# A change to a kernel

A Trainium2 kernel in Tile for eight cores. Each change is traced through the code before it is run; then its result is given, and at the end why.

## The inputs

From the reference program:

~~~python
D_MODEL = 1024
BATCH = 1
SEQ = 512
DEPTH = 1
NSA_HEADS = 8
NSA_KV_GROUPS = 2
NSA_HEAD_DIM = 64
CMP_LEN = 32
CMP_STRIDE = 16
CMP_HIDDEN = 256
SEL_BLOCK = 64
SEL_TOPK = 16
WINDOW = 512
MLA_HEADS = 8
MLA_NOPE = 64
MLA_ROPE = 32
MLA_V = 64
MLA_Q_RANK = 384
MLA_KV_RANK = 256
ROPE_THETA = 10000.0
D_FF = 4 * D_MODEL
Q_BLOCK = 128
EPS = 1e-6
FORCE_BONUS = 1000.0
NSA_HG = NSA_HEADS // NSA_KV_GROUPS
NSA_Q_DIM = NSA_HEADS * NSA_HEAD_DIM
NSA_KV_DIM = NSA_KV_GROUPS * NSA_HEAD_DIM
IN_SPLITS = (NSA_Q_DIM, NSA_KV_DIM, NSA_KV_DIM, NSA_KV_DIM, NSA_KV_DIM, NSA_KV_DIM, NSA_KV_DIM,
             3 * NSA_HEADS, MLA_Q_RANK, MLA_KV_RANK, MLA_ROPE, D_MODEL, D_MODEL)
IN_DIM = sum(IN_SPLITS)
kernel_name = 'hybrid_nsa_mla_gated_block'
_drawn_inputs = setup_float32
def setup_float32(seed: int = 0) -> dict:
    key = jax.random.key(0)
    ks = jax.random.split(key, 24)
    f32 = jnp.float32
    def nrm(k, shape, scale):
        return jax.random.normal(k, (DEPTH,) + shape, f32) * scale
    def gain(k, n):
        return 1.0 + 0.05 * jax.random.normal(k, (DEPTH, n), f32)
    dqk = MLA_NOPE + MLA_ROPE
    return {
        'x': jax.random.normal(ks[0], (BATCH, SEQ, D_MODEL), f32),
        'c': jax.random.normal(ks[1], (BATCH, D_MODEL), f32),
        'w_ada': nrm(ks[2], (D_MODEL, 6 * D_MODEL), 0.5 * D_MODEL ** -0.5),
        'b_ada': nrm(ks[3], (6 * D_MODEL,), 0.01),
        'g_mix': gain(ks[4], D_MODEL),
        'w_in': nrm(ks[5], (D_MODEL, IN_DIM), D_MODEL ** -0.5),
        'pe_ck': nrm(ks[6], (CMP_LEN, NSA_HEAD_DIM), 0.1),
        'w_ck1': nrm(ks[7], (CMP_LEN * NSA_HEAD_DIM, CMP_HIDDEN), (CMP_LEN * NSA_HEAD_DIM) ** -0.5),
        'w_ck2': nrm(ks[8], (CMP_HIDDEN, NSA_HEAD_DIM), CMP_HIDDEN ** -0.5),
        'pe_cv': nrm(ks[9], (CMP_LEN, NSA_HEAD_DIM), 0.1),
        'w_cv1': nrm(ks[10], (CMP_LEN * NSA_HEAD_DIM, CMP_HIDDEN), (CMP_LEN * NSA_HEAD_DIM) ** -0.5),
        'w_cv2': nrm(ks[11], (CMP_HIDDEN, NSA_HEAD_DIM), CMP_HIDDEN ** -0.5),
        'g_cq': gain(ks[12], MLA_Q_RANK),
        'w_uq': nrm(ks[13], (MLA_Q_RANK, MLA_HEADS * dqk), MLA_Q_RANK ** -0.5),
        'g_ckv': gain(ks[14], MLA_KV_RANK),
        'w_uk': nrm(ks[15], (MLA_KV_RANK, MLA_HEADS * MLA_NOPE), MLA_KV_RANK ** -0.5),
        'w_uv': nrm(ks[16], (MLA_KV_RANK, MLA_HEADS * MLA_V), MLA_KV_RANK ** -0.5),
        'w_o_nsa': nrm(ks[17], (NSA_Q_DIM, D_MODEL), NSA_Q_DIM ** -0.5),
        'w_o_mla': nrm(ks[18], (MLA_HEADS * MLA_V, D_MODEL), (MLA_HEADS * MLA_V) ** -0.5),
        'w_out': nrm(ks[19], (D_MODEL, D_MODEL), D_MODEL ** -0.5),
        'g_mlp': gain(ks[20], D_MODEL),
        'w_fc1': nrm(ks[21], (D_MODEL, D_FF), D_MODEL ** -0.5),
        'w_fc2': nrm(ks[22], (D_FF, D_MODEL), D_FF ** -0.5),
        'g_final': 1.0 + 0.05 * jax.random.normal(ks[23], (D_MODEL,), f32),
    }
def setup_float32(seed=0):
    import zlib
    import numpy as np
    out = dict(_drawn_inputs(seed))
    spreads = {}
    factors = {'b_ada': 3.367,
     'g_mix': 4.93,
     'pe_ck': 8.0,
     'w_ck1': 2.674,
     'pe_cv': 6.42,
     'g_cq': 8.0,
     'g_ckv': 8.0,
     'g_mlp': 3.844}
    for name, (base, spread) in spreads.items():
        noise = np.random.default_rng([zlib.crc32(name.encode()), seed]).standard_normal(out[name].shape)
        drawn = base * np.exp(spread * noise) if base else spread * noise
        out[name] = __import__('jax').numpy.asarray(drawn.astype(out[name].dtype))
    for name, factor in factors.items():
        out[name] = (out[name] * factor).astype(out[name].dtype)
    return out
def setup_inputs():
    return {k: jnp.asarray(v).astype(jnp.bfloat16) for k, v in setup_float32(0).items()}
~~~

## The kernel

This version passes the check below. Parts that the changes do not touch are left out, as marked.

~~~python
import numpy as np
from concourse import mybir, bass
RG = [list(range(8))]
ACT = mybir.ActivationFunctionType
ALU = mybir.AluOpType
AX = mybir.AxisListType
BF = mybir.dt.bfloat16
FH = mybir.dt.float16
F32 = mybir.dt.float32
EPS = 1e-6
BIG = 1e30
def input_shard_spec():
    a = ("core_a", "core_b", "hbm")
    b = ("core_b", "hbm")
    return {
        "c": (None, a),
        "w_ada": (None, a, None),
        "w_uq": (None, None, a),
        "w_uk": (None, None, a),
        "w_uv": (None, None, a),
        "w_ck1": (None, b, None),
        "w_cv1": (None, b, None),
# ... lines 23 to 30 left out
C_ONE, C_QM, C_SLOPE, C_VAL = 0, 8, 10, 11
NT = 12
H_MQ, H_BLK, H_FOLD, H_CE = 0, 128, 256, 320
NH = 352
# ... lines 35 to 66 left out
def kernel(tc, ins, outs):
    nc = tc.nc
    V, A, P, T, SP = nc.vector, nc.scalar, nc.gpsimd, nc.tensor, nc.sync
# ... lines 70 to 78 left out
    with tc.sbuf_pool(name="sb", bufs=1) as sb, tc.sbuf_pool(name="rot", bufs=3) as rot, tc.psum_pool(name="ps", bufs=2) as ps:
        def S(shape, dt, name):
            return sb.tile(shape, dt, name=name)
        def PT(tag, shape=(128, 512), dt=F32):
            return ps.tile(list(shape), dt, tag=tag, name=tag)
# ... lines 84 to 91 left out
        i16 = S([128, 128], FH, "i16")
# ... lines 93 to 95 left out
        A.dma_start(out=adaw[:, 0:2048], in_=ins["w_ada"][0][:, 0:2048])
        A.dma_start(out=x_sb[:, 0], in_=x_tok[:, 0])
# ... lines 98 to 104 left out
        AB = S([128, 8, 16], F32, "AB")
        AC = S([128, 8, 32], F32, "AC")
        L = S([128, 8, 512], FH, "L")
        LS = S([128, 8, 4], F32, "LS")
        KX = S([128, 2, 512], FH, "KX")
        VG = S([128, 8, 154], FH, "VG")
        HC = S([128, 8, 4, 31], FH, "HC")
        O = [S([128, 8, 256], BF, f"O{i}") for i in range(2)]
        Y = [S([128, 8, 256], BF, f"Y{i}") for i in range(2)]
        X2 = [S([128, 8, 256], BF, f"X2{i}") for i in range(2)]
        XS = S([128, 8, 4], F32, "XS")
        XF = S([128, 4, 128], BF, "XF")
        RS = [S([128, 8, 128], BF, f"RS{i}") for i in range(4)]
        OT = [S([128, 1024], BF, f"OT{i}") for i in range(4)]
# ... lines 119 to 137 left out
        ) as cc:
            sems = list(cc.sems)
            def exch(dst, src, repeat=None, rearrange=None, sizes=None):
                sm = sems.pop(0)
                inc = cc.remote_dma_broadcast_einops(dst, src, remote_sem=sm, repeat=repeat, rearrange=rearrange, sizes=sizes)
                cc.wait_inc(sm, inc, acquire=[dst])
            AG = "R p f -> S p R f"
            with tc.manual_schedule(engines={mybir.EngineType.PE, mybir.EngineType.Activation, mybir.EngineType.DVE, mybir.EngineType.SP}):
# ... lines 146 to 156 left out
                exch(AB[:], ab_mine[:], repeat=AG)
                def warm(n, src):
                    wp = PT("m")
                    for i in range(n):
                        T.matmul(wp[:], lhsT=adaw[:, 0:128], rhs=src, start=True, stop=True)
# ... lines 162 to 182 left out
                def col(lo, n):
                    return win[:, :, bass.ds(lo, n)]
                def loads(gate, *pairs, eng=SP):
                    for o_, i_ in pairs:
                        d = eng.dma_start(out=o_, in_=i_)
                        tc.add_manual_dep(d.ins, gate.ins.name, mybir.DependencyInfo(mybir.DependencyClass.Sync, mybir.DependencyReason.DATA), reason="loads behind an exchange")
# ... lines 189 to 225 left out
                def sq_act(xi, acc_, n):
                    A.activation(out=xj[:, 0, 0:n], in_=xi, func=ACT.Square, accum_out=acc_)
                def sq_dve(xi, acc_, n):
                    V.scalar_tensor_tensor(out=xj[:, 1, 0:n], in0=xi, scalar=1.0, in1=xi, op0=ALU.mult, op1=ALU.mult, accum_out=acc_)
# ... lines 230 to 240 left out
                def diag_act(o_, sc):
                    A.activation(out=o_, in_=i16[:], func=ACT.Copy, scale=sc)
                def diag_dve(o_, sc):
                    V.tensor_scalar(out=o_, in0=i16[:], scalar1=sc, scalar2=None, op0=ALU.mult)
# ... lines 245 to 247 left out
                def make_h(k):
                    xp_ = PT("ab"[k % 2])
                    for tt in range(4):
                        T.matmul(xp_[:, tt * 128:(tt + 1) * 128], lhsT=x_sb[:, tt, k * 128:(k + 1) * 128], rhs=dx[:, tt], start=True, stop=True)
                    if k % 2 == 0:
                        V.tensor_scalar(out=hT[:, k], in0=xp_[:], scalar1=Amix[:, k:k + 1], scalar2=mod[:, k:k + 1], op0=ALU.mult, op1=ALU.add)
                    else:
                        A.activation(out=hT[:, k], in_=xp_[:], func=ACT.Identity, scale=Amix[:, k:k + 1], bias=mod[:, k:k + 1])
                def proj(pt, w):
                    return [lambda k=k: T.matmul(pt, lhsT=w(k), rhs=hT[:, k], start=(k == 0), stop=(k == 7)) for k in range(8)]
                def run(*lists):
                    n = max(len(l) for l in lists)
                    pos = [0] * len(lists)
                    for i in range(n):
                        for j, l in enumerate(lists):
                            while pos[j] < len(l) and pos[j] * n < (i + 1) * len(l):
                                l[pos[j]]()
                                pos[j] += 1
# ... lines 266 to 281 left out
                A.activation(out=vmine[:, 0:130].rearrange("p (v d) -> p v d", v=2)[:, :, 0:64], in_=zv[:, 0:128].rearrange("p (v d) -> p v d", v=2), func=ACT.Copy)
                A.activation(out=vmine[:, 130:154], in_=zv[:, 128:152], func=ACT.Copy)
                exch(VG[:], vmine[:], repeat=AG)
                A.activation(out=expd[:], in_=phalf[:, 0:1], func=ACT.Exp)
                loads(
# ... lines 287 to 300 left out
                QZ = S([128, 512], FH, "QZ")
                V.tensor_scalar(out=QZ[0:64, :], in0=qk[0:64, :], scalar1=core[0:64, C_QM:C_QM + 1], scalar2=None, op0=ALU.mult)
                V.tensor_scalar(out=QZ[64:128, :], in0=qk[0:64, :], scalar1=core[64:128, C_QM:C_QM + 1], scalar2=None, op0=ALU.mult)
                bj = PT("m")
                T.matmul(bj[:], lhsT=ones16[0:1, :], rhs=jrow[:], start=True, stop=True)
                BJ = S([128, 512], F32, "BJ")
                A.activation(out=BJ[:], in_=bj[:], func=ACT.Copy, scale=core[:, C_SLOPE:C_SLOPE + 1])
                V.scalar_tensor_tensor(out=BJ[:, 384:512], in0=hc[:, H_MQ:H_MQ + 128], scalar=BIG, in1=BJ[:, 384:512], op0=ALU.mult, op1=ALU.add)
                BZ = S([128, 512], F32, "BZ")
                P.memset(BZ[:, 0:384], 0.0)
                P.tensor_scalar(out=BZ[:, 384:512], in0=hc[:, H_MQ:H_MQ + 128], scalar1=BIG, scalar2=None, op0=ALU.mult)
                cmb = S([128, 4, 31], F32, "cmb")
                P.tensor_scalar(out=cmb[:], in0=hc[:, NH:NH + 124].rearrange("p (t c) -> p t c", c=31), scalar1=BIG, scalar2=None, op0=ALU.mult)
                cej = S([128, 31], F32, "cej")
                P.tensor_scalar(out=cej[:], in0=hc[:, H_CE:H_CE + 31], scalar1=core[:, C_SLOPE:C_SLOPE + 1], scalar2=None, op0=ALU.mult)
                P.tensor_tensor(out=cmb[:], in0=cmb[:], in1=cej[:].unsqueeze(1).to_broadcast([128, 4, 31]), op=ALU.add)
                i32 = S([128, 128], F32, "i32")
                P.tensor_copy(out=i32[:], in_=i16[:])
                blk = S([128, 128], F32, "blk")
                P.tensor_copy(out=blk[:], in_=hc[:, H_BLK:H_BLK + 128])
                P.memset(wt[0:64, 0:512], -1.0)
                VM = S([128, 4, 65], FH, "VM")
                P.memset(VM[:, :, 64:65], 1.0)
                VC = S([31, 65], FH, "VC")
                P.memset(VC[:, 64:65], 1.0)
                one24 = S([128, 3, 8], F32, "one24")
                for i in range(3):
# ... lines 328 to 330 left out
                zl = PT("c")
                run(proj(zl[:], lambda k: wl[:, k, :]))
                lat = S([128, 512], FH, "lat")
                sql = S([128, 512], BF, "sql")
                A.activation(out=sql[:], in_=zl[:], func=ACT.Square)
                A.activation(out=lat[:], in_=zl[:], func=ACT.Copy, scale=gvec[:, 0:1])
                ck2 = ins["w_ck2"][0].rearrange("(s p) d -> p s d", p=128)
                cv2 = ins["w_cv2"][0].rearrange("(s p) d -> p s d", p=128)
                def branch(q, k, v, nm, bias, dve_copies, tags="aaaa", qscale=None):
                    st = {}
                    nb = S([128, 4], F32, nm + "nb")
                    js, ps_, pt = {}, {}, {}
                    def smax(qt):
                        n = (qt + 1) * 128
                        s = PT(tags[qt])
                        T.matmul(s[:, 0:n], lhsT=q[:, qt * 128:n], rhs=k(0, n), start=True, stop=True)
                        j = js[qt] = rot.tile([128, 512], F32, tag="j", name="j", bufs=4)
                        V.tensor_tensor_reduce(out=j[:, 0:n], in0=s[:, 0:n], in1=bias[:, 384 - qt * 128:512], scale=1.0, scalar=3.0e38, op0=ALU.add, op1=ALU.min, accum_out=nb[:, qt:qt + 1])
                    def sexp(qt):
                        n = (qt + 1) * 128
                        p = ps_[qt] = rot.tile([128, 512], FH, tag="p", name="p", bufs=4)
                        A.activation(out=p[:, 0:n], in_=js[qt][:, 0:n], func=ACT.Exp, scale=-1.0 if qscale is None else qscale[1][:, qt:qt + 1], bias=nb[:, qt:qt + 1])
                    def sbias(qt):
                        V.tensor_tensor(out=nb[:, qt:qt + 1], in0=nb[:, qt:qt + 1], in1=qscale[0][:, qt:qt + 1], op=ALU.mult)
                    def turn(qt):
                        n = (qt + 1) * 128
                        tp = PT("b", dt=FH)
                        for kt in range(qt + 1):
                            T.transpose(tp[:, kt * 128:(kt + 1) * 128], ps_[qt][:, kt * 128:(kt + 1) * 128], i16[:])
                        t = pt[qt] = rot.tile([128, 512], FH, tag="pt", name="pt", bufs=9)
                        if qt in dve_copies:
                            V.tensor_copy(t[:, 0:n], tp[:, 0:n])
                        else:
                            A.activation(out=t[:, 0:n], in_=tp[:, 0:n], func=ACT.Copy)
                    def pv(qt):
                        if qscale is None:
                            key, i, w = "o", qt, 4
                        else:
                            key, i, w = qt // 2, qt % 2, 2
                        if key not in st:
                            st[key] = PT("c", (128, w, 65))
                        for kt in range(qt + 1):
                            T.matmul(st[key][:, i], lhsT=pt[qt][:, kt * 128:(kt + 1) * 128], rhs=v(kt), start=(kt == 0), stop=(kt == qt))
                    def F(fn):
                        return [lambda i=i: fn(i) for i in range(4)]
                    return F(smax), F(sexp), F(turn), F(pv), F(sbias), st
                def vg(br):
                    return lambda kt: VG[:, bass.ds(pe_group + kt, 1), br * 65:br * 65 + 65].rearrange("p o d -> p (o d)")
                def norm(den, gcol, nm):
                    w = S([128, 4], F32, nm + "rw")
                    V.reciprocal(w[:], den)
                    V.tensor_tensor(out=w[:], in0=w[:], in1=gate[:, :, gcol], op=ALU.mult)
                    return w
                def add_branch(o, w, dst, qts=range(4)):
                    for qt in qts:
                        V.scalar_tensor_tensor(out=dst[:, qt, 0:64], in0=o[:, qt, 0:64], scalar=w[:, qt:qt + 1], in1=acc[:, qt], op0=ALU.mult, op1=ALU.add)
                def bc(w):
                    return w[:].unsqueeze(2).to_broadcast([128, 4, 64])
                QM = S([128, 512], FH, "QM")
                KM = S([128, 512], FH, "KM")
                o_tok = S([128, 4, 128], BF, "o_tok")
                acc = S([128, 4, 64], F32, "acc")
                gate = S([128, 4, 3], F32, "gate")
                s_max, s_exp, s_turn, s_pv, _, s_st = branch(QZ, lambda a, b: KX[:, 0, a:b], vg(0), "s", BJ, ())
                w_max, w_exp, w_turn, w_pv, _, w_st = branch(QZ, lambda a, b: KX[:, 1, a:b], vg(1), "w", BJ, ())
                rq = S([128, 4], F32, "rq")
                rqn = S([128, 4], F32, "rqn")
                m_max, m_exp, m_turn, m_pv, m_bias, m_st = branch(QM, lambda a, b: KM[:, a:b], lambda kt: VM[:, kt], "m", BZ, (0, 1), "aacc", (rq, rqn))
                zc = PT("c", (128, 248))
                zcm = [lambda k=k: T.matmul(zc[:], lhsT=wkc[:, k], rhs=hTf[:, bass.ds(pe_off + k * 512, 496)].rearrange("p (c e) -> p c e", e=16)[:, :, 0:8], start=(k == 0), stop=(k == 7)) for k in range(8)]
                s_max[0]()
                s_exp[0]()
                s_max[1]()
                zcm[0]()
                zcm[1]()
                lsp = PT("m", (128, 4))
                for tt in range(4):
                    T.matmul(lsp[:, tt:tt + 1], lhsT=sql[:, tt * 128:(tt + 1) * 128], rhs=onesb[:], start=True, stop=True)
                ls_mine = S([128, 4], F32, "ls_mine")
                V.tensor_copy(ls_mine[:], lsp[:])
                exch(LS[:], ls_mine[:], repeat=AG)
                exch(L[:], lat[:], repeat=AG)
                kab = S([128, 512], FH, "kab")
                V.tensor_tensor(out=kab[64:96, :], in0=qk[96:128, :], in1=wt[96:128, 1024:1536], op=ALU.mult)
# ... lines 415 to 424 left out
                V.tensor_scalar(out=lsum[:, 0], in0=lsum[:, 0], scalar1=96.0 / 384, scalar2=96.0 * EPS, op0=ALU.mult, op1=ALU.add)
                rk16 = S([128, 4], FH, "rk16")
                P.tensor_tensor(out=rk16[:], in0=lsum[:, 1], in1=mhalf[:, 0:4], op=ALU.pow)
                P.tensor_tensor(out=rq[:], in0=lsum[:, 0], in1=mhalf[:, 0:4], op=ALU.pow)
                P.tensor_scalar(out=rqn[:], in0=rq[:], scalar1=-1.0, scalar2=None, op0=ALU.mult)
                Fk = S([128, 248], FH, "Fk")
                Fv = S([128, 248], FH, "Fv")
                P.memset(Fk[64:128, 247:248], 0.0)
                P.memset(Fv[0:64, 247:248], 0.0)
                g_f = A.activation(out=Fk[0:64, :], in_=zc[0:64, :], func=ACT.Copy)
                A.activation(out=Fv[64:128, :], in_=zc[64:128, :], func=ACT.Copy)
                s_exp[2]()
                s_exp[3]()
# ... lines 438 to 442 left out
                    (w2c[:, 0, :, 64:128], ck2),
                    (w2c[:, 1, :, 0:64], cv2),
                )
                tg = S([128, 2, 512], BF, "tg")
                w_max[0]()
                s_turn[0]()
                w_max[1]()
                w_exp[0]()
                s_turn[1]()
                warm(2, hT[:, 0])
                hidq = PT("m", (128, 2, 2, 32))
                for kv, F in ((0, Fk), (1, Fv)):
                    for h2 in range(2):
                        for a in range(4):
                            T.matmul(hidq[:, kv, h2, 31:32], lhsT=w1c[:, kv, a, h2 * 128:(h2 + 1) * 128], rhs=pe16[:, kv * 4 + a:kv * 4 + a + 1], start=(a == 0), stop=(a == 3))
                        for a in range(4):
                            T.matmul(hidq[:, kv, h2, 0:31], lhsT=w1c[:, kv, a, h2 * 128:(h2 + 1) * 128], rhs=F[:].rearrange("p (c e) -> p c e", e=8)[:, :, 2 * a], start=(a == 0), stop=(a == 3))
                krf = PT("c")
                T.matmul(krf[64:128, :], lhsT=hc[64:128, H_FOLD:H_FOLD + 64], rhs=kab[64:128, :], start=True, stop=True)
                A.activation(out=KM[64:128, :], in_=krf[64:128, :], func=ACT.Copy)
                V.tensor_copy(uq[:, :, 96:112], uq[:, :, 80:96])
                V.tensor_copy(uq[:, :, 112:128], uq[:, :, 64:80])
                hbias = S([128, 4], F32, "hbias")
                V.tensor_copy(hbias[:], hidq[:, :, :, 31].rearrange("p k h -> p (k h)"))
                hpart = S([128, 4, 31], FH, "hpart")
                g_hid = V.tensor_tensor(out=hpart[:], in0=hidq[:, :, :, 0:31].rearrange("p k h c -> p (k h) c"), in1=hbias[:].unsqueeze(2).to_broadcast([128, 4, 31]), op=ALU.add)
                exch(HC[:], hpart[:], repeat="R p v f -> S p R v f")
                gt24 = S([128, 4, 3, 8], F32, "gt24")
                P.tensor_tensor(out=gt24[:].rearrange("p t i h -> p t (i h)"), in0=VG[:, 0:4, 130:154], in1=one24[:].rearrange("p i h -> p (i h)").unsqueeze(1).to_broadcast([128, 4, 24]), op=ALU.mult)
                s_turn[2]()
                w_exp[1]()
                loads(
                    g_hid,
                    (wg[:, :, 0, :], col(pid * 128 + 1976, 128)),
                    (wg[:, :, 1, :], col(pid * 128 + 3000, 128)),
                    (adaw[:, 2048:4096], ins["w_ada"][0][:, 2048:4096]),
                    (adaw[:, 4096:6144], ins["w_ada"][0][:, 4096:6144]),
                    (wo[0:64], ins["w_o_nsa"][0].rearrange("(s p) n -> p s n", p=64)),
                    (wo[64:128], ins["w_o_mla"][0].rearrange("(s p) n -> p s n", p=64)),
                    (xr[:], x_tok[:, :, bass.ds(pid * 128, 128)]),
                    (w1[:, 0:2], w1v[:, 0:2]),
                )
                w_max[2]()
                V.tensor_reduce(out=gate[:].rearrange("p t i -> p (t i)"), in_=gt24[:].rearrange("p t i h -> p (t i) h"), axis=AX.X, op=ALU.add)
                qp, kp = PT("a"), PT("c")
                for s in range(3):
                    T.matmul(qp[:], lhsT=uq[:, s], rhs=L[:, s], start=(s == 0), stop=(s == 2))
                V.tensor_tensor(out=QM[:], in0=qp[:], in1=wt[:, 0:512], op=ALU.mult)
                rkp = PT("m")
                for tt in range(4):
                    T.matmul(rkp[0:64, tt * 128:(tt + 1) * 128], lhsT=rk16[:, tt:tt + 1].to_broadcast([128, 64]), rhs=i16[:], start=True, stop=True)
                rkb = S([64, 512], F32, "rkb")
                A.activation(out=rkb[:], in_=rkp[0:64, :], func=ACT.Copy)
                for s in range(2):
                    T.matmul(kp[0:64, :], lhsT=ukv[:, s, 0:64], rhs=L[:, 3 + s], start=(s == 0), stop=(s == 1))
                V.tensor_tensor(out=KM[0:64, :], in0=kp[0:64, :], in1=rkb[:], op=ALU.mult)
                s_turn[3]()
                w_exp[2]()
                w_max[3]()
                hsum = PT("m", (128, 4, 31))
                for i in range(4):
                    T.matmul(hsum[:].rearrange("p v c -> p (v c)"), lhsT=i16[:], rhs=HC[:, bass.ds(pe_group + i, 1)].rearrange("p o v c -> p (o v c)"), start=(i == 0), stop=(i == 3))
                hth = S([128, 4, 31], FH, "hth")
                A.activation(out=hth[:], in_=hsum[:], func=ACT.Tanh, scale=0.5)
                A.activation(out=gate[:], in_=gate[:], func=ACT.Tanh, scale=0.5)
                P.tensor_scalar(out=gate[:], in0=gate[:], scalar1=0.5, scalar2=0.5, op0=ALU.mult, op1=ALU.add)
                P.tensor_tensor(out=gate[:, 0, 0:1], in0=gate[:, 0, 0:1], in1=core[:, C_VAL:C_VAL + 1], op=ALU.mult)
                w_turn[0]()
                m_max[0]()
                m_max[1]()
                w_exp[3]()
                hid = S([128, 4, 31], FH, "hid")
                V.scalar_tensor_tensor(out=hid[:], in0=hth[:], scalar=1.0, in1=hsum[:], op0=ALU.add, op1=ALU.mult)
                w_turn[1]()
                ckp = PT("m", (128, 2, 64))
                for h2 in range(2):
                    T.matmul(ckp[:, 0, 0:31], lhsT=w2c[:, 0, h2], rhs=hid[:, h2], start=(h2 == 0), stop=(h2 == 1))
                for h2 in range(2):
                    T.matmul(ckp[0:31, 1, :], lhsT=hid[:, 2 + h2], rhs=w2c[:, 1, h2, 0:64], start=(h2 == 0), stop=(h2 == 1))
                m_bias[0]()
                m_exp[0]()
                m_max[2]()
                m_bias[1]()
                m_exp[1]()
                KC = S([128, 31], FH, "KC")
                V.tensor_scalar(out=KC[:], in0=ckp[:, 0, 0:31], scalar1=0.5, scalar2=None, op0=ALU.mult)
                V.tensor_scalar(out=VC[:, 0:64], in0=ckp[0:31, 1, :], scalar1=0.5, scalar2=None, op0=ALU.mult)
                m_max[3]()
                m_bias[2]()
                w_turn[2]()
                m_exp[2]()
                m_bias[3]()
                zg0 = PT("a")
                pg0 = proj(zg0[:], lambda k: wg[:, k, 0])
                zg1 = PT("a")
                pg1 = proj(zg1[:], lambda k: wg[:, k, 1])
                vp = PT("m", (128, 4, 64))
                for tt in range(4):
                    for s in range(2):
                        T.matmul(vp[:, tt], lhsT=L[:, 3 + s, tt * 128:(tt + 1) * 128], rhs=ukv[:, s, 64:128], start=(s == 0), stop=(s == 1))
                run(s_pv)
                V.tensor_tensor(out=VM[:, :, 0:64], in0=vp[:], in1=rk16[:].unsqueeze(2).to_broadcast([128, 4, 64]), op=ALU.mult)
                w_turn[3]()
                m_exp[3]()
                m_turn[0]()
                pg = pg0 + pg1
                def g(n):
                    for _ in range(n):
                        pg.pop(0)()
                g(2)
                cs = PT("m", (128, 4, 31))
                for qt in range(4):
                    T.matmul(cs[:, qt], lhsT=QZ[:, qt * 128:(qt + 1) * 128], rhs=KC[:], start=True, stop=True)
                csm = S([128, 4, 31], F32, "csm")
                V.tensor_tensor(out=csm[:], in0=cs[:], in1=cmb[:], op=ALU.add)
                cnb = S([128, 4], F32, "cnb")
                V.tensor_reduce(out=cnb[:], in_=csm[:], axis=AX.X, op=ALU.min)
                V.tensor_tensor(out=csm[:], in0=cnb[:].unsqueeze(2).to_broadcast([128, 4, 31]), in1=csm[:], op=ALU.subtract)
                m_turn[1]()
                g(1)
                run(w_pv)
                cp = S([128, 4, 31], FH, "cp")
                A.activation(out=cp[:], in_=csm[:], func=ACT.Exp)
                sw = norm(s_st["o"][:, :, 64], 1, "s")
                V.tensor_tensor(out=acc[:], in0=s_st["o"][:, :, 0:64], in1=bc(sw), op=ALU.mult)
                m_turn[2]()
                m_turn[3]()
                ctp = PT("m", (31, 512))
                for qt in range(4):
                    T.matmul(ctp[:, qt * 128:(qt + 1) * 128], lhsT=cp[:, qt], rhs=i16[:], start=True, stop=True)
                cpt = S([31, 512], FH, "cpt")
                A.activation(out=cpt[:], in_=ctp[:], func=ACT.Copy)
                m_pv[0]()
                m_pv[1]()
                g(2)
                co = PT("m", (128, 4, 65))
                for qt in range(4):
                    T.matmul(co[:, qt], lhsT=cpt[:, qt * 128:(qt + 1) * 128], rhs=VC[:], start=True, stop=True)
                ww = norm(w_st["o"][:, :, 64], 2, "w")
                add_branch(w_st["o"], ww, acc)
                m_pv[2]()
                m_pv[3]()
                adap2 = PT("b", (128, 32))
                for b in range(32):
                    T.matmul(adap2[:, b:b + 1], lhsT=adaw[:, (b + 16) * 128:(b + 17) * 128], rhs=ccol[:], start=True, stop=True)
                ac_mine = S([128, 32], F32, "ac_mine")
                mw = S([128, 4], F32, "mrw")
                for hf in range(2):
                    V.reciprocal(mw[:, 2 * hf:2 * hf + 2], m_st[hf][:, :, 64])
                cw = norm(co[:, :, 64], 0, "c")
                for hf in range(2):
                    add_branch(co, cw, o_tok, range(2 * hf, 2 * hf + 2))
                    for i in range(2):
                        A.activation(out=o_tok[:, 2 * hf + i, 64:128], in_=m_st[hf][:, i, 0:64], func=ACT.Copy, scale=mw[:, 2 * hf + i:2 * hf + i + 1])
                    g(2)
                    otp = PT("m", (128, 256), BF)
                    for t2 in range(2):
                        T.transpose(otp[:, t2 * 128:(t2 + 1) * 128], o_tok[:, 2 * hf + t2], ib[:])
                    om = S([128, 256], BF, f"om{hf}")
                    g_o = A.activation(out=om[:], in_=otp[:], func=ACT.Copy)
                    exch(O[hf][:], om[:], repeat=AG)
                    if hf == 0:
                        V.tensor_copy(ac_mine[:], adap2[:])
                        exch(AC[:], ac_mine[:], repeat=AG)
                xrp = PT("m", (128, 512), BF)
                for tt in range(4):
                    T.transpose(xrp[:, tt * 128:(tt + 1) * 128], xr[:, tt], ib[:])
                g(len(pg))
                xrT = S([128, 512], BF, "xrT")
                A.activation(out=xrT[:], in_=xrp[:], func=ACT.Copy)
                A.activation(out=tg[:, 0], in_=zg0[:], func=ACT.Tanh, scale=0.5)
                A.activation(out=tg[:, 1], in_=zg1[:], func=ACT.Tanh, scale=0.5)
                A.activation(out=expd[:], in_=phalf[:, 0:1], func=ACT.Sqrt)
                loads(
                    g_o,
                    (wout[:], ins["w_out"][0].rearrange("(s p) n -> p s n", p=128)),
                    (w1[:, 2:4], w1v[:, 2:4]),
                )
                V.tensor_reduce(out=mod[:, 16:48], in_=AC[:].rearrange("p r c -> p c r"), axis=AX.X, op=ALU.add)
                V.tensor_tensor(out=mod[:, 16:48], in0=mod[:, 16:48], in1=prmT[:, 16:48], op=ALU.add)
                modh = S([128, 24], FH, "modh")
# ... lines 624 to 633 left out
                gfw = S([128, 8, 16], F32, "gfw")
                V.tensor_copy(gfw[:], prmT[:, 104:112].unsqueeze(2).to_broadcast([128, 8, 16]))
                xrA = BJ
                V.tensor_scalar(out=xrA[:], in0=xrT[:], scalar1=Aown[:, 0:1], scalar2=None, op0=ALU.mult)
                y_mine = S([128, 512], BF, "y_mine")
                x2_mine = S([128, 512], BF, "x2_mine")
                hs = [slice(0, 256), slice(256, 512)]
                for hf in range(2):
                    pa, pb = PT("a", (128, 256)), PT("b", (128, 256))
                    for s in range(8):
                        T.matmul(pa[:], lhsT=wo[0:64, s], rhs=O[hf][0:64, s], start=(s == 0), stop=(s == 7))
                        T.matmul(pb[:], lhsT=wo[64:128, s], rhs=O[hf][64:128, s], start=(s == 0), stop=(s == 7))
                    t1 = rot.tile([128, 256], FH, tag="t1", name="t1", bufs=2)
                    t2 = rot.tile([128, 256], FH, tag="t2", name="t2", bufs=2)
                    V.scalar_tensor_tensor(out=t1[:], in0=tg[:, 0, hs[hf]], scalar=1.0, in1=pa[:], op0=ALU.add, op1=ALU.mult)
                    V.scalar_tensor_tensor(out=t2[:], in0=tg[:, 1, hs[hf]], scalar=1.0, in1=pb[:], op0=ALU.add, op1=ALU.mult)
                    g_y = V.tensor_tensor(out=y_mine[:, hs[hf]], in0=t1[:], in1=t2[:], op=ALU.add)
                    exch(Y[hf][:], y_mine[:, hs[hf]], repeat=AG)
                gtr = S([128, 1024], FH, "gtr")
                for i in range(2):
                    gtp = PT("c")
                    for k in range(4):
                        T.matmul(gtp[:, k * 128:(k + 1) * 128], lhsT=modh[:, 16 + 4 * i + k:17 + 4 * i + k].to_broadcast([128, 128]), rhs=i16[:], start=True, stop=True)
                    A.activation(out=gtr[:, 512 * i:512 * i + 512], in_=gtp[:], func=ACT.Copy)
                gF = S([128, 128], F32, "gF")
                gfp = PT("m", (128, 128))
                T.matmul(gfp[:], lhsT=gfw[:].rearrange("p c a -> p (c a)"), rhs=i32[:], start=True, stop=True)
                A.activation(out=gF[:], in_=gfp[:], func=ACT.Copy)
                loads(
                    g_y,
                    (w1[:, 4:6], w1v[:, 4:6]),
                    (w1[:, 6:8], w1v[:, 6:8]),
                )
                warm(3, hT[:, 0])
                x2s = S([128, 512], BF, "x2s")
                sq2 = S([128, 512], BF, "sq2")
                sp2 = PT("m", (128, 4))
                for hf in range(2):
                    xp = PT("a", (128, 256))
                    for s in range(8):
                        T.matmul(xp[:], lhsT=wout[:, s], rhs=Y[hf][:, s], start=(s == 0), stop=(s == 7))
                    V.scalar_tensor_tensor(out=x2s[:, hs[hf]], in0=xp[:], scalar=gtaA[:, 0:1], in1=xrA[:, hs[hf]], op0=ALU.mult, op1=ALU.add)
                    exch(X2[hf][:], x2s[:, hs[hf]], repeat=AG)
                    V.scalar_tensor_tensor(out=x2_mine[:, hs[hf]], in0=xp[:], scalar=gta[:, 0:1], in1=xrT[:, hs[hf]], op0=ALU.mult, op1=ALU.add)
                    A.activation(out=sq2[:, hs[hf]], in_=x2_mine[:, hs[hf]], func=ACT.Square)
                warm(4, hT[:, 0])
                for tt in range(4):
                    T.matmul(sp2[:, tt:tt + 1], lhsT=sq2[:, tt * 128:(tt + 1) * 128], rhs=onesb[:], start=True, stop=True)
                xs_mine = S([128, 4], F32, "xs_mine")
                V.tensor_copy(xs_mine[:], sp2[:])
                exch(XS[:], xs_mine[:], repeat=AG)
                xtp2 = PT("m", (128, 4, 128), BF)
                for tt in range(4):
                    T.transpose(xtp2[:, tt], x2_mine[:, tt * 128:(tt + 1) * 128], ib[:])
                xf_mine = S([128, 4, 128], BF, "xf_mine")
                g_xf = V.tensor_copy(xf_mine[:], xtp2[:])
                exch(XF[:], xf_mine[:], rearrange="R (S a) t e -> S (R a) t e")
                bcp = PT("m", (128, 4))
                for m in range(4):
                    for k in range(8):
                        T.matmul(bcp[:, m:m + 1], lhsT=w1[:, k, m * 128:(m + 1) * 128], rhs=modh[:, k:k + 1], start=(k == 0), stop=(k == 7))
                bcol = S([128, 4], F32, "bcol")
                A.activation(out=bcol[:], in_=bcp[:], func=ACT.Copy)
                loads(
                    g_xf,
# ... lines 699 to 708 left out
                def stats():
                    V.tensor_reduce(out=ms2[:], in_=XS[:].rearrange("p r c -> p c r"), axis=AX.X, op=ALU.add)
                    V.tensor_scalar(out=ms2[:], in0=ms2[:], scalar1=1.0 / 1024, scalar2=EPS, op0=ALU.mult, op1=ALU.add)
                    A.activation(out=std2[:], in_=ms2[:], func=ACT.Sqrt)
                    srp = PT("m")
                    for tt in range(4):
                        T.matmul(srp[:, tt * 128:(tt + 1) * 128], lhsT=std2[:, tt:tt + 1].to_broadcast([128, 128]), rhs=i16[:], start=True, stop=True)
                    A.activation(out=sbc[:], in_=srp[:], func=ACT.Copy)
                    V.reciprocal(rinv[:], ms2[:])
                def fc1_main(hf, m, u):
                    for k in range(8):
                        T.matmul(u[:, hs[hf]], lhsT=w1[:, k, m * 128:(m + 1) * 128], rhs=X2[hf][:, k], start=(k == 0 and hf == 0), stop=(k == 7 and hf == 1), skip_group_check=True)
                def fc1_end(m, u):
                    uv = rot.tile([128, 512], F32, tag="j", name="j", bufs=4)
                    V.scalar_tensor_tensor(out=uv[:], in0=sbc[:], scalar=bcol[:, m:m + 1], in1=u[:], op0=ALU.mult, op1=ALU.add)
                    if m < 3:
                        ur = rot.tile([128, 512], BF, tag="ur", name="ur", bufs=2)
                        A.activation(out=ur[:], in_=uv[:], func=ACT.Relu)
                        A.activation(out=f[:, m], in_=ur[:], func=ACT.Square)
                    else:
                        V.scalar_tensor_tensor(out=f[:, m], in0=uv[:], scalar=0.0, in1=uv[:], op0=ALU.max, op1=ALU.mult)
                parts = {}
                def fc2_mm(tt, h2, fp, ms):
                    for m in ms:
                        T.matmul(fp[:], lhsT=f[:, m, tt * 128:(tt + 1) * 128], rhs=w2[:, m, h2 * 512:(h2 + 1) * 512], start=(m == 0), stop=(m == 3))
                def fc2_close(tt, h2, fp):
                    if h2 == 0:
                        parts[tt] = rot.tile([128, 1024], BF, tag="part", name="part", bufs=4)
                    part = parts[tt]
                    V.scalar_tensor_tensor(out=part[:, h2 * 512:(h2 + 1) * 512], in0=fp[:], scalar=rinv[:, tt:tt + 1], in1=gtr[:, h2 * 512:(h2 + 1) * 512], op0=ALU.mult, op1=ALU.mult)
                    if tt == 3:
                        exch(RS[tt][64 * h2:64 * h2 + 64], part[:, h2 * 512:(h2 + 1) * 512], rearrange="R (S a) (c e) -> S (c a) R e", sizes=dict(e=128, a=16))
                    elif h2 == 1:
                        exch(RS[tt][:], part[:], rearrange="R (S a) (c e) -> S (c a) R e", sizes=dict(e=128, a=16))
                def fc2(tt, h2):
                    fp = PT("cm"[tt % 2])
                    fc2_mm(tt, h2, fp, range(4))
                    fc2_close(tt, h2, fp)
                sms, s3s = {}, {}
                def final_sum(tt):
                    sm = PT("ab"[tt % 2], (128, 128))
                    T.matmul(sm[:], lhsT=ib[:], rhs=XF[:, tt], start=True, stop=False)
                    for r in range(8):
                        T.matmul(sm[:], lhsT=ib[:], rhs=RS[tt][:, r], start=False, stop=(r == 7))
                    j3 = rot.tile([128, 128], F32, tag="j3", name="j3")
                    s3 = rot.tile([128, 1], F32, tag="s3", name="s3", bufs=4)
                    A.activation(out=j3[:], in_=sm[:], func=ACT.Square, accum_out=s3[:])
                    sms[tt], s3s[tt] = sm, s3
                def final_out(tt):
                    s3p = PT("ba"[tt % 2], (128, 1))
                    T.matmul(s3p[:], lhsT=blk[:], rhs=s3s[tt][:], start=True, stop=True)
                    r3 = rot.tile([128, 1], F32, tag="r3", name="r3")
                    A.activation(out=r3[:], in_=s3p[:], func=ACT.Sqrt, scale=1.0 / 1024, bias=epsc[:, 0:1])
                    V.reciprocal(r3[:], r3[:])
                    xo = rot.tile([128, 128], BF, tag="xo", name="xo", bufs=4)
                    V.scalar_tensor_tensor(out=xo[:], in0=sms[tt][:], scalar=r3[:, 0:1], in1=gF[:], op0=ALU.mult, op1=ALU.mult)
                    exch(OT[tt][:], xo[:], repeat="R (c a) e -> S (R a) (c e)", sizes=dict(a=16))
                    SP.dma_start(out=out[tt * 128:(tt + 1) * 128, :], in_=OT[tt][:])
# ... lines 767 to 798 left out
~~~

## The check

Each version is built for the chip and then run in the instruction-level simulator with its race detector on. The run must end, and the outputs must be finite and agree with the reference within bounds. A version can fail by a data race, a semaphore race, a deadlock, NaN or inf, wrong values, a read of memory that it has not written, or a refusal by the build. The simulator fills memory that was never written with NaN and refuses most reads of bytes that still belong to an earlier tile. Tile gives a tile its slot at its first write; tiles of one tag take their slots in the order in which the code first writes them, while other ready work may be reordered; a deadlock over slots is found when the kernel is built. The race detector takes semaphore waits and drains, with what follows from them, as order. Queue order serves between TensorE's matmuls and transposes, except in the row-tile case below; on another engine it does not order a compute instruction's write after an earlier compute instruction's read, whatever the distance. It also counts as data races, when nothing orders them, two engines on one PSUM bank and 32-partition quadrant, reads included; two matmuls from different row tiles of one tiling mode into one bank and quadrant; and two Pool instructions in which different Q7 cores both read or both write the same 16 partitions, the cores being counted from each operand's start partition. A wait on an engine's compute instruction covers its earlier compute instructions. Most reads of SBUF or PSUM bytes last written under another tensor's name are refused, padding included.

## Change 1, to the kernel above

~~~diff
--- before.py
+++ after.py
@@ -392,10 +392,10 @@
                 acc = S([128, 4, 64], F32, "acc")
                 gate = S([128, 4, 3], F32, "gate")
                 s_max, s_exp, s_turn, s_pv, _, s_st = branch(QZ, lambda a, b: KX[:, 0, a:b], vg(0), "s", BJ, ())
-                w_max, w_exp, w_turn, w_pv, _, w_st = branch(QZ, lambda a, b: KX[:, 1, a:b], vg(1), "w", BJ, ())
+                w_max, w_exp, w_turn, w_pv, _, w_st = branch(QZ, lambda a, b: KX[:, 1, a:b], vg(1), "w", BJ, (2, 3))
                 rq = S([128, 4], F32, "rq")
                 rqn = S([128, 4], F32, "rqn")
-                m_max, m_exp, m_turn, m_pv, m_bias, m_st = branch(QM, lambda a, b: KM[:, a:b], lambda kt: VM[:, kt], "m", BZ, (0, 1), "aacc", (rq, rqn))
+                m_max, m_exp, m_turn, m_pv, m_bias, m_st = branch(QM, lambda a, b: KM[:, a:b], lambda kt: VM[:, kt], "m", BZ, (0, 1, 2, 3), "caca", (rq, rqn))
                 zc = PT("c", (128, 248))
                 zcm = [lambda k=k: T.matmul(zc[:], lhsT=wkc[:, k], rhs=hTf[:, bass.ds(pe_off + k * 512, 496)].rearrange("p (c e) -> p c e", e=16)[:, :, 0:8], start=(k == 0), stop=(k == 7)) for k in range(8)]
                 s_max[0]()
@@ -449,6 +449,8 @@
                 w_max[1]()
                 w_exp[0]()
                 s_turn[1]()
+                w_max[2]()
+                w_exp[1]()
                 warm(2, hT[:, 0])
                 hidq = PT("m", (128, 2, 2, 32))
                 for kv, F in ((0, Fk), (1, Fv)):
@@ -469,8 +471,6 @@
                 exch(HC[:], hpart[:], repeat="R p v f -> S p R v f")
                 gt24 = S([128, 4, 3, 8], F32, "gt24")
                 P.tensor_tensor(out=gt24[:].rearrange("p t i h -> p t (i h)"), in0=VG[:, 0:4, 130:154], in1=one24[:].rearrange("p i h -> p (i h)").unsqueeze(1).to_broadcast([128, 4, 24]), op=ALU.mult)
-                s_turn[2]()
-                w_exp[1]()
                 loads(
                     g_hid,
                     (wg[:, :, 0, :], col(pid * 128 + 1976, 128)),
@@ -482,23 +482,24 @@
                     (xr[:], x_tok[:, :, bass.ds(pid * 128, 128)]),
                     (w1[:, 0:2], w1v[:, 0:2]),
                 )
-                w_max[2]()
+                rkp = PT("m")
+                for tt in range(4):
+                    T.matmul(rkp[0:64, tt * 128:(tt + 1) * 128], lhsT=rk16[:, tt:tt + 1].to_broadcast([128, 64]), rhs=i16[:], start=True, stop=True)
+                rkb = S([64, 512], F32, "rkb")
+                A.activation(out=rkb[:], in_=rkp[0:64, :], func=ACT.Copy)
+                w_max[3]()
+                s_turn[2]()
+                w_exp[2]()
                 V.tensor_reduce(out=gate[:].rearrange("p t i -> p (t i)"), in_=gt24[:].rearrange("p t i h -> p (t i) h"), axis=AX.X, op=ALU.add)
                 qp, kp = PT("a"), PT("c")
                 for s in range(3):
                     T.matmul(qp[:], lhsT=uq[:, s], rhs=L[:, s], start=(s == 0), stop=(s == 2))
                 V.tensor_tensor(out=QM[:], in0=qp[:], in1=wt[:, 0:512], op=ALU.mult)
-                rkp = PT("m")
-                for tt in range(4):
-                    T.matmul(rkp[0:64, tt * 128:(tt + 1) * 128], lhsT=rk16[:, tt:tt + 1].to_broadcast([128, 64]), rhs=i16[:], start=True, stop=True)
-                rkb = S([64, 512], F32, "rkb")
-                A.activation(out=rkb[:], in_=rkp[0:64, :], func=ACT.Copy)
                 for s in range(2):
                     T.matmul(kp[0:64, :], lhsT=ukv[:, s, 0:64], rhs=L[:, 3 + s], start=(s == 0), stop=(s == 1))
                 V.tensor_tensor(out=KM[0:64, :], in0=kp[0:64, :], in1=rkb[:], op=ALU.mult)
                 s_turn[3]()
-                w_exp[2]()
-                w_max[3]()
+                w_exp[3]()
                 hsum = PT("m", (128, 4, 31))
                 for i in range(4):
                     T.matmul(hsum[:].rearrange("p v c -> p (v c)"), lhsT=i16[:], rhs=HC[:, bass.ds(pe_group + i, 1)].rearrange("p o v c -> p (o v c)"), start=(i == 0), stop=(i == 3))
@@ -508,48 +509,41 @@
                 P.tensor_scalar(out=gate[:], in0=gate[:], scalar1=0.5, scalar2=0.5, op0=ALU.mult, op1=ALU.add)
                 P.tensor_tensor(out=gate[:, 0, 0:1], in0=gate[:, 0, 0:1], in1=core[:, C_VAL:C_VAL + 1], op=ALU.mult)
                 w_turn[0]()
-                m_max[0]()
-                m_max[1]()
-                w_exp[3]()
+                for qt in range(4):
+                    m_max[qt]()
+                    if qt:
+                        m_bias[qt - 1]()
+                m_bias[3]()
+                w_turn[1]()
+                m_exp[0]()
+                m_exp[1]()
                 hid = S([128, 4, 31], FH, "hid")
                 V.scalar_tensor_tensor(out=hid[:], in0=hth[:], scalar=1.0, in1=hsum[:], op0=ALU.add, op1=ALU.mult)
-                w_turn[1]()
                 ckp = PT("m", (128, 2, 64))
                 for h2 in range(2):
                     T.matmul(ckp[:, 0, 0:31], lhsT=w2c[:, 0, h2], rhs=hid[:, h2], start=(h2 == 0), stop=(h2 == 1))
                 for h2 in range(2):
                     T.matmul(ckp[0:31, 1, :], lhsT=hid[:, 2 + h2], rhs=w2c[:, 1, h2, 0:64], start=(h2 == 0), stop=(h2 == 1))
-                m_bias[0]()
-                m_exp[0]()
-                m_max[2]()
-                m_bias[1]()
-                m_exp[1]()
+                w_turn[2]()
                 KC = S([128, 31], FH, "KC")
                 V.tensor_scalar(out=KC[:], in0=ckp[:, 0, 0:31], scalar1=0.5, scalar2=None, op0=ALU.mult)
                 V.tensor_scalar(out=VC[:, 0:64], in0=ckp[0:31, 1, :], scalar1=0.5, scalar2=None, op0=ALU.mult)
-                m_max[3]()
-                m_bias[2]()
-                w_turn[2]()
                 m_exp[2]()
-                m_bias[3]()
                 zg0 = PT("a")
                 pg0 = proj(zg0[:], lambda k: wg[:, k, 0])
                 zg1 = PT("a")
                 pg1 = proj(zg1[:], lambda k: wg[:, k, 1])
+                pg = pg0 + pg1
+                def g(n):
+                    for _ in range(n):
+                        pg.pop(0)()
                 vp = PT("m", (128, 4, 64))
                 for tt in range(4):
                     for s in range(2):
                         T.matmul(vp[:, tt], lhsT=L[:, 3 + s, tt * 128:(tt + 1) * 128], rhs=ukv[:, s, 64:128], start=(s == 0), stop=(s == 1))
-                run(s_pv)
                 V.tensor_tensor(out=VM[:, :, 0:64], in0=vp[:], in1=rk16[:].unsqueeze(2).to_broadcast([128, 4, 64]), op=ALU.mult)
                 w_turn[3]()
                 m_exp[3]()
-                m_turn[0]()
-                pg = pg0 + pg1
-                def g(n):
-                    for _ in range(n):
-                        pg.pop(0)()
-                g(2)
                 cs = PT("m", (128, 4, 31))
                 for qt in range(4):
                     T.matmul(cs[:, qt], lhsT=QZ[:, qt * 128:(qt + 1) * 128], rhs=KC[:], start=True, stop=True)
@@ -558,59 +552,65 @@
                 cnb = S([128, 4], F32, "cnb")
                 V.tensor_reduce(out=cnb[:], in_=csm[:], axis=AX.X, op=ALU.min)
                 V.tensor_tensor(out=csm[:], in0=cnb[:].unsqueeze(2).to_broadcast([128, 4, 31]), in1=csm[:], op=ALU.subtract)
+                run(s_pv)
+                m_turn[0]()
+                g(2)
+                sw = norm(s_st["o"][:, :, 64], 1, "s")
+                V.tensor_tensor(out=acc[:], in0=s_st["o"][:, :, 0:64], in1=bc(sw), op=ALU.mult)
                 m_turn[1]()
-                g(1)
+                g(2)
                 run(w_pv)
                 cp = S([128, 4, 31], FH, "cp")
                 A.activation(out=cp[:], in_=csm[:], func=ACT.Exp)
-                sw = norm(s_st["o"][:, :, 64], 1, "s")
-                V.tensor_tensor(out=acc[:], in0=s_st["o"][:, :, 0:64], in1=bc(sw), op=ALU.mult)
                 m_turn[2]()
-                m_turn[3]()
+                g(2)
                 ctp = PT("m", (31, 512))
                 for qt in range(4):
                     T.matmul(ctp[:, qt * 128:(qt + 1) * 128], lhsT=cp[:, qt], rhs=i16[:], start=True, stop=True)
                 cpt = S([31, 512], FH, "cpt")
                 A.activation(out=cpt[:], in_=ctp[:], func=ACT.Copy)
+                ww = norm(w_st["o"][:, :, 64], 2, "w")
+                add_branch(w_st["o"], ww, acc, range(2))
+                m_turn[3]()
                 m_pv[0]()
                 m_pv[1]()
+                add_branch(w_st["o"], ww, acc, range(2, 4))
                 g(2)
-                co = PT("m", (128, 4, 65))
-                for qt in range(4):
-                    T.matmul(co[:, qt], lhsT=cpt[:, qt * 128:(qt + 1) * 128], rhs=VC[:], start=True, stop=True)
-                ww = norm(w_st["o"][:, :, 64], 2, "w")
-                add_branch(w_st["o"], ww, acc)
-                m_pv[2]()
-                m_pv[3]()
                 adap2 = PT("b", (128, 32))
                 for b in range(32):
                     T.matmul(adap2[:, b:b + 1], lhsT=adaw[:, (b + 16) * 128:(b + 17) * 128], rhs=ccol[:], start=True, stop=True)
                 ac_mine = S([128, 32], F32, "ac_mine")
+                A.activation(out=ac_mine[:], in_=adap2[:], func=ACT.Copy)
+                exch(AC[:], ac_mine[:], repeat=AG)
+                co = PT("m", (128, 4, 65))
+                for qt in range(4):
+                    T.matmul(co[:, qt], lhsT=cpt[:, qt * 128:(qt + 1) * 128], rhs=VC[:], start=True, stop=True)
+                m_pv[2]()
+                m_pv[3]()
+                A.activation(out=tg[:, 0], in_=zg0[:], func=ACT.Tanh, scale=0.5)
                 mw = S([128, 4], F32, "mrw")
-                for hf in range(2):
-                    V.reciprocal(mw[:, 2 * hf:2 * hf + 2], m_st[hf][:, :, 64])
+                V.reciprocal(mw[:, 0:2], m_st[0][:, :, 64])
                 cw = norm(co[:, :, 64], 0, "c")
                 for hf in range(2):
+                    if hf == 1:
+                        V.reciprocal(mw[:, 2:4], m_st[1][:, :, 64])
                     add_branch(co, cw, o_tok, range(2 * hf, 2 * hf + 2))
                     for i in range(2):
                         A.activation(out=o_tok[:, 2 * hf + i, 64:128], in_=m_st[hf][:, i, 0:64], func=ACT.Copy, scale=mw[:, 2 * hf + i:2 * hf + i + 1])
-                    g(2)
+                    if hf == 0:
+                        g(3)
                     otp = PT("m", (128, 256), BF)
                     for t2 in range(2):
                         T.transpose(otp[:, t2 * 128:(t2 + 1) * 128], o_tok[:, 2 * hf + t2], ib[:])
                     om = S([128, 256], BF, f"om{hf}")
                     g_o = A.activation(out=om[:], in_=otp[:], func=ACT.Copy)
                     exch(O[hf][:], om[:], repeat=AG)
-                    if hf == 0:
-                        V.tensor_copy(ac_mine[:], adap2[:])
-                        exch(AC[:], ac_mine[:], repeat=AG)
                 xrp = PT("m", (128, 512), BF)
                 for tt in range(4):
                     T.transpose(xrp[:, tt * 128:(tt + 1) * 128], xr[:, tt], ib[:])
                 g(len(pg))
                 xrT = S([128, 512], BF, "xrT")
                 A.activation(out=xrT[:], in_=xrp[:], func=ACT.Copy)
-                A.activation(out=tg[:, 0], in_=zg0[:], func=ACT.Tanh, scale=0.5)
                 A.activation(out=tg[:, 1], in_=zg1[:], func=ACT.Tanh, scale=0.5)
                 A.activation(out=expd[:], in_=phalf[:, 0:1], func=ACT.Sqrt)
                 loads(
~~~

### Trace

1. The hunks, in order.
 - Branch "w" copies turns 2 and 3 on DVE. Branch "m" copies all four on DVE, with score tags "caca" for "aacc".
 - `w_max[2]`, `w_exp[1]` move ahead of `warm(2, ...)`.
 - `s_turn[2]`, `w_exp[1]` leave their place before `loads`.
 - `rkp`/`rkb` (tag m), `w_max[3]`, `s_turn[2]`, `w_exp[2]` now precede the gate reduce. `w_exp[3]` follows `s_turn[3]`.
 - The four `m_max` run in one loop with `m_bias`, then `m_exp[0..1]`. `w_turn` positions shift.
 - `g` is defined earlier. `run(s_pv)` follows the `csm` work. `sw`/`acc` move up.
 - The "w" `add_branch` is split in two. `adap2` is copied by ACT and `exch(AC)` precedes `co`. `tg[:, 0]` is read earlier. `mw` is split, and the `g` counts change.

2. Tag p (4 slots): does any `sexp` ask for a slot whose reader comes later in the code? Slots: s0..s3, then w0..w3, then m0..m3.
 - w0 needs `s_turn[0]`, printed before `w_exp[0]`.
 - w1 needs `s_turn[1]`, directly before `w_max[2]`, `w_exp[1]`.
 - w2 needs `s_turn[2]`, the line before it. w3 needs `s_turn[3]`, the line before it.
 - m0 and m1 need `w_turn[0]` and `w_turn[1]`; both precede `m_exp[0]`.
 - m2 needs `w_turn[2]`, before `KC`. m3 needs `w_turn[3]`, the line before.
 Every release is earlier than its request.

3. Tag j (4 slots). `w_max[2]` takes s2's slot, released by `s_exp[2]`, printed before `tg`; `w_max[3]` takes s3's, released by `s_exp[3]`. In the loop, `m_max[0]` needs `w_exp[0]`, `m_max[1]` needs `w_exp[1]`, `m_max[2]` needs `w_exp[2]`, and `m_max[3]` needs `w_exp[3]`, which now stands after `s_turn[3]`, ahead of the loop. With `w_exp[3]` in its old place after `m_max[1]`, DVE would still have been served from behind; the move keeps it in front.

4. Tag pt (9 slots). Eight are taken by s0..s3 and w0..w3; `m_turn[0]` takes the ninth. `m_turn[1]` needs s0's tile read by `s_pv`; `run(s_pv)` is printed before `m_turn[0]`. `m_turn[2]` and `m_turn[3]` need s1 and s2, read in the same run. No wait points forward.

5. PSUM tag c (2 banks), in first-write order: zl, zc, krf, kp, m0, m2, s "o", w "o", m_st[0], m_st[1].
 - kp follows zc, whose readers `Fk`, `Fv` are early. m0 follows krf, read by the ACT copy into `KM[64:128, :]`. m2 follows kp, read by the DVE write of `KM[0:64, :]`, before the loop.
 - s "o" follows m0 and w "o" follows m2, both read by `tensor_tensor_reduce`.
 - m_st[0], first written in `m_pv[0]`, needs s "o" done: its last reader is the `acc` multiply, before `m_turn[1]`.
 - m_st[1], first written in `m_pv[2]`, needs w "o" done: its last reader is `add_branch(w_st["o"], ww, acc, range(2, 4))`, printed after `m_pv[1]` and before `m_pv[2]`.
 Does that `add_branch` wait for `m_pv[2]`? It reads `ww`, `acc` and w "o" only, so no cycle exists.

6. Tag a: w0..w3, qp, m1, m3, zg0, zg1, then `pa`. `zg0` is first written at the first `g(2)`, after m1 was reduced; `zg1` at the ninth popped matmul, after m3. Tag b: each turn tile has one copy right after it; `adap2` follows `m_turn[3]`'s predecessor, and its single reader is the ACT copy that follows.

7. Tag m: wp, hidq, rkp, hsum, ckp, vp, cs, ctp, co, otp, otp, xrp. rkp takes wp's bank (PE use only). hsum needs `g_hid`. ckp needs `rkb`. vp needs `hid`, issued on DVE before vp's matmuls. cs needs `KC` and `VC`. ctp needs `VM`. co needs the `csm` add. otp 0 needs `cpt`. otp 1 needs co finished: the second `add_branch(co, ...)` precedes its transposes. xrp needs `om0`. All backward.

8. Is `tg[:, 0]` now taken from a partial sum? Pops before it: `g(2)` after `m_turn[0]` (k=0,1), after `m_turn[1]` (k=2,3), after `m_turn[2]` (k=4,5), after the second half of `add_branch(w)` (k=6,7). That is 8, exactly `pg0`, whose last has `stop=(k == 7)`. Then `g(3)` gives 11, and `g(len(pg))` the last 5 before `tg[:, 1]`. Both gates are complete at their reads.

9. Are the new operands legal? ACT reads fp32 `adap2` in PSUM and writes fp32 SBUF; DVE copies FH PSUM to FH SBUF. The Trainium skill's PSUM page lets ScalarE and VectorE read any dtype there at element alignment, and neither makes a narrow write into PSUM here. Every DVE line moved has at most one PSUM input: `add_branch` has `o` only, and `hid` has `hsum` only.

10. Do values appear before they are read?
 - `rk16` is written on Pool before `rkp` either way. `m_exp[qt]` needs `nb` scaled: `m_bias[0..2]` come in trips 1..3 and `m_bias[3]` after the loop, all before `m_exp[0]`.
 - `sw` reads `gate[:, :, 1]`, finished by the Tanh and Pool lines earlier. `acc` is written fully before either "w" half, and ranges 0..1 and 2..3 cover it.
 - `mw[:, 0:2]` is ready for hf 0, `mw[:, 2:4]` at the start of hf 1. `VM` precedes `m_pv[0]`.

11. The exchange order: AC now pops its semaphore before O[0], on all eight cores alike, one semaphore per `exch`. `ac_mine` is written whole by ACT before sending, and `cc.wait_inc(..., acquire=[dst])` still precedes the `mod[:, 16:48]` reduce. The opening of `tc.collective`, which gives `cc.sems`, is in left-out lines; the number of pops is unchanged. `adaw[:, 2048:6144]` is loaded after `g_hid`, earlier than `adap2`.

12. Could two engines meet on one bank? Readers and writers of each PSUM tile are data dependents; `add_branch(w)` on DVE and `m_pv` on PE use different c banks. ACT reads `zg0` while PE writes `zg1`: separate tiles, and PSUM tiles are padded to a bank. krf's row tile (64..127) is followed in its bank by m0 only after the ACT read, so no row tiles overlap.

13. Weighing: no step left a fault. The riskiest access is m_st[1]'s claim of the c bank of w "o", closed by the `range(2, 4)` line before `m_pv[2]`; next is the early `tg[:, 0]`, closed by the count of eight pops. The forecast is that the version passes.

Verdict before the run: it passes the check (chance of passing: 91 in 100).

### Result

The version passed the check.

## Why change 1 passed

A near version produced NaN or inf:

~~~text
concourse.bass_interp.WorkerFailure: Worker process crashed during simulation: 1 (exit code 1), 2 (exit code 1), 3 (exit code 1), 5 (exit code 1), 6 (exit code 1), 7 (exit code 1)
Worker 1 raised bass_rust.NonfiniteError: dt.float32@j_607_set:[[512, 128], [1, 128]]_acted has 487 nonfinite elements, 2.972412109375%
(The other workers' errors are in this exception's `raised`, and on stderr.)
~~~

From that version to this one:

~~~diff
--- before.py
+++ after.py
@@ -452,4 +452,5 @@
                 w_max[2]()
                 w_exp[1]()
+                warm(2, hT[:, 0])
                 hidq = PT("m", (128, 2, 2, 32))
                 for kv, F in ((0, Fk), (1, Fv)):
@@ -524,6 +525,4 @@
                 for h2 in range(2):
                     T.matmul(ckp[0:31, 1, :], lhsT=hid[:, 2 + h2], rhs=w2c[:, 1, h2, 0:64], start=(h2 == 0), stop=(h2 == 1))
-                m_bias[0]()
-                m_exp[0]()
                 w_turn[2]()
                 KC = S([128, 31], FH, "KC")
~~~

The easiest break is the shared `nb` column in branch "m". `smax` leaves the row minimum of `j` in `nb`, `sbias` multiplies it in place by `rq`, and `sexp` computes Exp with scale `rqn` = -rq and bias `nb`. With one `m_bias[qt]`, the argument is rq*(min - j), never above zero, so Exp stays at or below 1. The code decides this: `sbias` is not idempotent, so each column must pass it exactly once before its `sexp`.

In the passing version the loop's `m_bias[qt - 1]()` and the following `m_bias[3]()` give one call per column, and `m_exp[0]()` follows once.

The near version kept a leftover `m_bias[0]()` and `m_exp[0]()` after `ckp`. Column 0 then held min*rq*rq, and the second Exp took rq*(rq*min - j), which is no longer bounded by zero. The message names an fp32 `j` tile read 128 wide, as `sexp(0)` reads it; 487 of 128*128 = 16384 is its 2.972412109375%. It does not name the branch, but every other 128-wide `sexp(0)` is the same in the version that passed, so this is the second read of `js[0]` of "m". The `warm(2, hT[:, 0])` that also differs only writes a PSUM tile nobody reads.

Slots hold too: w "o" is last read by `add_branch(w_st["o"], ww, acc, range(2, 4))`, ahead of `m_pv[2]()`, which claims its c bank.

The trace in hindsight. The forecast was right. No step's conclusion is false, but two are worded wrongly. Step 1 says that `tg[:, 0]` is read earlier; it is written earlier, and `zg0` is read. Step 12 says that `add_branch(w)` and `m_pv` use different c banks; that holds for `m_pv[0]` and `m_pv[1]` only, since m_st[1], written by `m_pv[2]` and `m_pv[3]`, takes the bank of w "o", as step 5 has it, after its last read. Step 10 decided it for the near fault: it set `m_bias[0..2]` in trips 1..3 and `m_bias[3]` after the loop, each before `m_exp[0]`; it checked order and listed each call once, though without saying that a second call would spoil the bound. Recounts hold: eight pops before `tg[:, 0]`, then three and five, sixteen in all; nine `pt` slots; the c order ending with m_st[1] on the bank of w "o". Step 11 rested on left-out lines for the opening of `tc.collective`, which gives `cc.sems`; the pass settles that AC ahead of O[0] is accepted by the simulator. Whether the same holds on a chip is not run.

To carry over. When a reordering moves a call that updates a buffer in place, such as a bias scaling before an Exp, count that each index is updated exactly once and that no copy of the call remains at the old place.
